# A change to a kernel

A Trainium2 kernel in raw Bass. Each change is traced through the code before it is run; then its result is given, and at the end why.

## The inputs

From the reference program:

~~~python
D_MODEL = 1024
BATCH = 1
SEQ = 512
DEPTH = 1
POOL_WINDOWS = (2, 4, 8, 16)
POOL_GROUPS = 4
POOL_GROUP_DIM = 128
POOL_WIDTH = POOL_GROUPS * POOL_GROUP_DIM
ATTN_HEADS = 8
ATTN_HEAD_DIM = 128
ATTN_WIDTH = ATTN_HEADS * ATTN_HEAD_DIM
KV_DIM = ATTN_HEAD_DIM
IDX_HEADS = 4
IDX_DIM = 64
TOPK_MAX = 256
Q_BLOCK = 128
N_BUCKETS = 32
MAX_DISTANCE = 128
N_MEM = 256
MEM_HEADS = 4
MEM_HEAD_DIM = 128
MEM_WIDTH = MEM_HEADS * MEM_HEAD_DIM
D_FF = -(-8 * D_MODEL // (3 * 256)) * 256
EPS = 1e-6
IN_SPLITS = (POOL_WIDTH, ATTN_WIDTH, KV_DIM, KV_DIM, IDX_HEADS * IDX_DIM, IDX_DIM, IDX_HEADS, D_MODEL, D_MODEL)
IN_WIDTH = sum(IN_SPLITS)
DEPTH_2 = 2
HEAD_DIM = 64
ATTN_WIDTH_2 = D_MODEL
N_Q_HEADS = ATTN_WIDTH_2 // HEAD_DIM
N_KV_HEADS = N_Q_HEADS // 4
Q_PER_KV = N_Q_HEADS // N_KV_HEADS
KV_WIDTH = N_KV_HEADS * HEAD_DIM
WINDOW = 128
ATTN_BLOCK = 128
D_INNER = D_MODEL
SSM_HEAD_DIM = 64
N_SSM_HEADS = D_INNER // SSM_HEAD_DIM
N_SSM_GROUPS = 2
D_STATE = 128
def setup_inputs(seed=0):
    out = dict(first_inputs(seed))
    for name, value in second_inputs(seed + 1).items():
        if name != "x":
            out[name + "_2"] = value
    return out
def setup_inputs(seed=0):
    import zlib
    import numpy as np
    out = dict(_drawn_inputs(seed))
    spreads = {}
    factors = {'norm_mix_post': 3.158,
     'pool_scale': 2.955,
     'norm_mem_pre': 3.69,
     'norm_mem_post': 3.562,
     'norm_ffn_pre': 3.335,
     'norm_ffn_post': 4.828,
     'conv_b_2': 7.653,
     'd_skip_2': 3.964,
     'ssm_norm_w_2': 24.552,
     'sinks_2': 4.912}
    for name, (base, spread) in spreads.items():
        noise = np.random.default_rng([zlib.crc32(name.encode()), seed]).standard_normal(out[name].shape)
        drawn = base * np.exp(spread * noise) if base else spread * noise
        out[name] = __import__('jax').numpy.asarray(drawn.astype(out[name].dtype))
    for name, factor in factors.items():
        out[name] = (out[name] * factor).astype(out[name].dtype)
    return out
~~~

## The kernel

This version passes the check below. Parts that the changes do not touch are left out, as marked.

~~~python
from contextlib import ExitStack
import numpy as np
import concourse.bass as bass
from concourse import mybir
F32 = mybir.dt.float32
F32R = mybir.dt.float32r
I32 = mybir.dt.int32
ALU = mybir.AluOpType
ACT = mybir.ActivationFunctionType
AX = mybir.AxisListType.X
P = 128
T = 512
# ... lines 13 to 52 left out
SIGNALS = (
# ... lines 54 to 57 left out
    "hi", "squared", "rstd", "copied", "relu", "rowed", "exped", "tanhed", "conv_begun",
    "lo", "summed", "scaled", "step", "indexed", "chosen", "masked", "evened", "moved", "gated", "updated",
    "convolved", "decay", "chunked", "merged",
)
class Memory:
    def __init__(self, nc, ctx, ins, out):
# ... lines 64 to 69 left out
        self.bank, self.unit = {}, {}
# ... lines 71 to 88 left out
        self.psum = [ctx.enter_context(nc.psum_tensor(f"bank{b}", [P, T], F32)) for b in range(8)]
# ... lines 90 to 112 left out
        self.vM = at("vM", Z + 4, [P, 2, T])
        self.qM = at("qM", Z + 8, [P, 4, T])
        self.PM = at("PM", Z + 57, [P, 2, 4 * NM])
        self.PMT = at("PMT", Z + 65, [P, 2, 2 * T])
        self.MAH = at("MAH", Z + 73, [P, 4, T], F32R)
        self.MAL = at("MAL", Z + 81, [P, 4, T], F32R)
# ... lines 119 to 229 left out
def tensor_program(e, m, s):
    psum = m.psum
    emptied = {}
    place = {"block": 0, "tile": 0}
    A_hi, A_lo = (lambda k: m.AH[:, k, :]), (lambda k: m.AL[:, k, :])
    def free(b):
        if b in emptied:
            e.wait_ge(*emptied[b])
    def product(o, hi, lo, nk, key, ks=None, cols=P, more=False, need=None, parts="hl"):
        for k in ks or range(nk):
# ... lines 240 to 245 left out
            if "h" in parts:
                w = e.matmul(o, wh, hi(k), start=k == 0, stop=False, skip_group_check=True)
                if b == 0 and u:
                    w.then_inc(*s["unit_read"].add(u - 1))
                w = e.matmul(o, wl, hi(k), start=False, stop=False, skip_group_check=True)
            if "l" in parts:
                w = e.matmul(o, wh, lo(k), start=False, stop=k == nk - 1, skip_group_check=True)
# ... lines 253 to 257 left out
    def next_bank():
        place["tile"] += 1
        return place["tile"] % 2
    def dense(hi, lo, nk, key, reader, n=T, at=None, **how):
        b = m.bank[key] = next_bank() if at is None else at
        free(b)
        product(psum[b][0:how.get("cols", P), 0:n], hi, lo, nk, key, **how)
        emptied[b] = s[reader](*key)
    def group(hi, lo, nk, keys, reader, stage, between=None, before=None):
        m.bank.update((key, 2 + i) for i, key in enumerate(keys))
        for k in range(nk):
            if before:
                before(k)
            e.wait_ge(*s["hi"](*stage, k))
            at = place["block"]
            for i, key in enumerate(keys):
                if k == 0:
                    free(2 + i)
                product(psum[2 + i][:, :], hi, lo, nk, key, ks=[k], more=True, parts="h")
# ... lines 277 to 279 left out
            e.wait_ge(*s["lo"](*stage, k))
            for i, key in enumerate(keys):
                product(psum[2 + i][:, :], hi, lo, nk, key, ks=[k], more=True, parts="l")
        for i, key in enumerate(keys):
            emptied[2 + i] = s[reader](*key)
    def mm(o, l, r, start, stop):
        return e.matmul(o, l, r, start=start, stop=stop, skip_group_check=True)
# ... lines 287 to 289 left out
    def keep_at_work(n):
        free(5)
        for i in range(n):
            mm(psum[5][:, 0:256], m.IDENT, m.CON[:, 0:256], True, True)
    def total(key, n=KD, nt=NT):
        e.wait_ge(*s["summed"](key, n - 2))
        free(7)
        for q in range(nt):
            mm(psum[7][:, q:q + 1], m.SUMS[:, q * P:(q + 1) * P], m.ONEC, q == 0, False)
        e.wait_ge(*s["squared"](key, n - 1))
        for q in range(nt):
            w = mm(psum[7][:, q:q + 1], m.SQ[:, (n - 1) % 2, q * P:(q + 1) * P], m.ONEC, False, True)
        w.then_inc(*s["total"].add(key))
        emptied[7] = s["step"](key, "v")
    def spread(key, slot, c=None, nt=NT):
        c = 36 + 8 * slot if c is None else c
        e.wait_ge(*s["step"](key, "root"))
        free(6)
        for q in range(nt):
            w = mm(psum[6][:, q * P:(q + 1) * P], m.ST[:, c + q:c + q + 1].to_broadcast([P, P]), m.IDENT, q == 0, True)
        w.then_inc(*s["spread"].add(key))
        emptied[6] = s["updated"]("x", key, KD - 1) if key in ("out", "memout", "down") else s["rstd"](key)
    def shifted_total(L, k):
        e.wait_ge(*s["updated"]("z", L, k))
        first = k == KD - 2
        if first:
            free(6)
        for q in range(NT):
            w = mm(psum[6][:, q:q + 1], m.X[:, k, q * P:(q + 1) * P], m.ONEC, first and q == 0, not first)
        if first:
            e.wait_ge(*s["summed"](("ln", L), k))
            free(7)
            src = m.SUMS
        else:
            w.then_inc(*s["total"].add("rest", L))
            emptied[6] = s["step"](("ln", L), "rest")
            e.wait_ge(*s["squared"](("ln", L), k))
            src = m.SQ[:, k % 2, :]
        for q in range(NT):
            w = mm(psum[7][:, q:q + 1], src[:, q * P:(q + 1) * P], m.ONEC, first and q == 0, not first)
        if not first:
            w.then_inc(*s["total"].add(("ln", L)))
            emptied[7] = s["step"](("ln", L), "v")
    def shifted_spread(L, b, c, made, reader):
        e.wait_ge(*s["step"](("ln", L), made))
        free(b)
        for q in range(NT):
            w = mm(psum[b][:, q * P:(q + 1) * P], m.ST[:, c + q:c + q + 1].to_broadcast([P, P]), m.IDENT, q == 0, True)
        w.then_inc(*s["spread"].add(("ln", L), b))
        emptied[b] = reader
    e.wait_ge(*s["zeros"]())
    for i in range(WARM):
        mm(psum[7][:, :], m.UP[:, 0, 0:P], m.UP[:, 0, 0:T], True, True)
# ... lines 343 to 352 left out
    emptied[2] = s["indexed"]("w")
    dense(A_hi, A_lo, KD, ("pool", 0), "scaled")
    e.wait_ge(*s["scaled"]("v"))
    free(5)
# ... lines 357 to 359 left out
    emptied[5] = s["copied"]("v")
    def index_scores(q, heads=range(4)):
# ... lines 362 to 364 left out
        for h in heads:
            half, b = slice(64 * (h % 2), 64 * (h % 2) + 64), 2 + h % 2
            free(b)
            mm(psum[b][:, 0:keys], m.qI[half, h // 2, q * P:(q + 1) * P], m.kI[half, 0:keys], True, True).then_inc(
                *s["scores"].add("index", q, h))
            emptied[b] = s["relu"](q, h)
    index_scores(1)
    for g in range(4):
        if g < 3:
            dense(A_hi, A_lo, KD, ("pool", g + 1), "scaled")
        if g == 0:
            free(4)
            mm(psum[4][0:8, 0:384], m.PAR[0:32, Q_TAB:Q_TAB + 8], m.CON[0:32, C_HOT:C_HOT + 384], True, True).then_inc(
                *s["rows"].add())
            emptied[4] = s["rowed"]()
    def poolgate(j):
        dense(A_hi, A_lo, KD, ("poolgate", j), "gated")
    def pool_part(j):
        dense(lambda k: m.BH[:, 4 + k, :], lambda k: m.BL[:, 4 + k, :], 4, ("a", j), "merged", more=j % 2 == 0,
              need=lambda k: e.wait_ge(*s["lo"]("mixed", k)))
    poolgate(0)
    index_scores(2, (0, 1))
    for g in range(4):
        e.wait_ge(*s["lo"]("pooled", g))
        dense(lambda k: m.BH[:, g, :], lambda k: m.BL[:, g, :], 1, ("mixed", g), "lo", more=g < 3)
# ... lines 390 to 397 left out
        poolgate(j + 1)
        pool_part(j)
        pool_part(j + 1)
    def query(h):
        dense(A_hi, A_lo, KD, ("q", h), "scaled")
    def logits(h):
        t = h % 2
        e.wait_ge(*s["scaled"]("q", h))
        for q, (b, c, last) in ((0, (2, 0, 0)), (2, (2, 128, 1)), (1, (3, 0, 1)), (3, (4, 0, 1))):
            keys = (q + 1) * P
            if c == 0:
                free(b)
            w = mm(psum[b][:, c:c + keys], m.qC[:, t, q * P:(q + 1) * P], m.kT[:, 0:keys], c == 0, True)
            if last:
                w.then_inc(*s["scores"].add("att", h, b))
        for b in (2, 3, 4):
            emptied[b] = s["masked"](h, b)
    def turn_probs(h):
        t = h % 2
        e.wait_ge(*s["evened"](h))
        for b, blocks in ((5, (0,)), (6, (1, 3)), (7, (2,))):
            free(b)
            c = 0
            for kb in blocks:
                for q in range(kb, NT):
                    w = turn(psum[b][:, c:c + P], m.PR[:, t, MASK_AT[q] + kb * P:MASK_AT[q] + (kb + 1) * P])
                    c += P
            w.then_inc(*s["turned"].add("att", h, b))
            emptied[b] = s["moved"](h) if b == 6 else s["copied"]("pt", h, b)
    def weigh_values(h):
        t, b = h % 2, next_bank()
        m.bank["att", h] = b
        e.wait_ge(*s["copied"]("pt", h, 7))
        e.wait_ge(*s["moved"](h))
        free(b)
        for kb in range(NT):
            w = mm(psum[b][:, kb * P:T], m.vTM[:, kb, :], m.PT[:, t, TURN_AT[kb]:TURN_AT[kb] + T - kb * P],
                   kb == 0, kb == NT - 1)
        w.then_inc(*s["values"].add("att", h))
        emptied[b] = s["lo"]("att", h)
    e.wait_ge(*s["copied"]("v"))
    def attgate(j):
        dense(A_hi, A_lo, KD, ("attgate", j), "gated", at=2 + j % 2 if j > 1 else None)
    query(0)
    attgate(0)
    logits(0)
    query(1)
    attgate(1)
    logits(1)
    query(2)
    turn_probs(0)
    weigh_values(0)
    logits(2)
    turn_probs(1)
    for h in range(3, 8):
        query(h)
        weigh_values(h - 2)
        logits(h)
        turn_probs(h - 1)
    attgate(2)
    weigh_values(6)
    turn_probs(7)
    attgate(3)
    weigh_values(7)
    for j in range(KD):
        dense(lambda k: m.BH[:, k, :], lambda k: m.BL[:, k, :], KD, ("b", j), "updated",
              need=lambda k: e.wait_ge(*s["lo"]("att", k)))
        if 0 < j < KD - 3:
            attgate(j + 3)
    group(A_hi, A_lo, KD, [("out", j) for j in range(4)], "copied", ("merged",))
    total("memrows", nt=2)
    for j in range(4, KD):
        dense(A_hi, A_lo, KD, ("out", j), "copied")
    total("out")
    spread("memrows", 0, c=48, nt=2)
    for j in range(4):
        dense(lambda k: m.MH[:, k, :], lambda k: m.ML[:, k, :], KD, ("km", j), "scaled", n=NM,
              need=lambda k: e.wait_ge(*s["lo"]("memrows", k)))
        if j == 1:
            spread("out", 1)
# ... lines 478 to 484 stand in the diff
        e.wait_ge(*split(m, s, u))
        for kk in range(2):
            k = 2 * v + kk
            for t in range(2):
                o, tk, w = psum[vb[t]][:, :], slice(t * P, (t + 1) * P), slice(kk * T, (kk + 1) * T)
                if k == 0:
                    free(vb[t])
                first = mm(o, m.MH[:, k, tk], m.WH[:, u % RING, w], k == 0, False)
                if kk == 0 and t == 0:
                    first.then_inc(*s["unit_read"].add(u - 1))
                mm(o, m.MH[:, k, tk], m.WL[:, u % RING, w], False, False)
                last = mm(o, m.ML[:, k, tk], m.WH[:, u % RING, w], False, k == KD - 1)
                if k == KD - 1:
                    last.then_inc(*s["tile"].add("vm", t))
                    emptied[vb[t]] = s["scaled"]("vm", t)
        place["block"] += BLOCKS
    def mem_logits(h):
        e.wait_ge(*s["scaled"]("qm", h))
        e.wait_ge(*s["scaled"]("km", 3))
        for q in range(NT):
            b = 2 + 2 * (h % 2) + q // 2
            if q % 2 == 0:
                free(b)
            w = mm(psum[b][:, (q % 2) * NM:(q % 2 + 1) * NM], m.qM[:, h, q * P:(q + 1) * P], m.kM[:, h, :],
                   q % 2 == 0, True)
            if q % 2:
                w.then_inc(*s["scores"].add("mem", h, q))
                emptied[b] = s["exped"]("mem", h, q)
    def mem_turn(h):
        t = h % 2
        e.wait_ge(*s["evened"]("mem", h))
        for b in range(2):
            free(b)
            for q in range(NT):
                w = turn(psum[b][:, q * P:(q + 1) * P], m.PM[:, t, q * NM + b * P:q * NM + (b + 1) * P])
            w.then_inc(*s["turned"].add("mem", h, b))
            emptied[b] = s["moved"]("mem", h) if b else s["copied"]("pmt", h)
    def mem_values(h):
# ... lines 523 to 533 stand in the diff
    mem_logits(0)
    value_unit(2)
    mem_logits(1)
    value_unit(3)
    mem_turn(0)
    mem_logits(2)
    mem_values(0)
    mem_turn(1)
    mem_logits(3)
    mem_values(1)
    mem_turn(2)
    def mem_head(k):
        if k == 2:
            mem_turn(3)
        elif k:
            mem_values(2 if k == 1 else 3)
    MA = (lambda k: m.MAH[:, k, :]), (lambda k: m.MAL[:, k, :])
    group(*MA, 4, [("memout", j) for j in range(4)], "copied", ("mematt",), before=mem_head)
    for j in range(4, KD):
        dense(*MA, 4, ("memout", j), "copied", more=j % 2 == 0)
    total("memout")
    keep_at_work(4)
    spread("memout", 1)
    keep_at_work(5)
    group(A_hi, A_lo, KD, [("gate", 0), ("up", 0), ("gate", 1), ("up", 1)], "scaled", ("ffn",),
          between=lambda: total("ffn"))
    spread("ffn", 0)
    for j in range(2, KF):
        dense(A_hi, A_lo, KD, ("gate", j), "scaled")
        dense(A_hi, A_lo, KD, ("up", j), "scaled")
    for j in range(KD):
        dense(lambda k: m.DH[:, k, :], lambda k: m.DL[:, k, :], KF, ("down", j), "copied",
              need=lambda k: e.wait_ge(*s["lo"]("d", k)))
    total("down")
    keep_at_work(4)
    spread("down", 1)
    keep_at_work(5)
    for L in range(2):
        def step_rates():
            b = m.bank["dt", L] = next_bank()
            free(b)
            u = place["block"] // BLOCKS
            e.wait_ge(*s[f"raw{u % RING}"](u))
            for k in range(KD):
                row = 64 * (k % 2)
                w = mm(psum[b][row:row + 64, :], m.RAW[:, u % RING, k * P:k * P + 64], m.X[:, k, :], k < 2, k >= KD - 2)
                if k == 0:
                    w.then_inc(*s["unit_read"].add(u - 1))
            w.then_inc(*s["tile"].add("dt", L))
            m.unit["dt", L] = u
            place["block"] += BLOCKS
            emptied[b] = s["scaled"]("dt", L)
        group(A_hi, A_lo, KD, [("xbc", L, j) for j in range(4)], "convolved", ("layer", L))
        step_rates()
        for i in range(2):
            dense(A_hi, A_lo, KD, ("kw", L, i), "copied")
        for i in range(2):
            dense(A_hi, A_lo, KD, ("vw", L, i), "copied")
        for j in range(4, 12):
            dense(A_hi, A_lo, KD, ("xbc", L, j), "convolved")
            if j == 4:
                for i in range(2):
                    e.wait_ge(*s["copied"]("vw", L, i))
                    free(3 + i)
                    for q in range(NT):
                        w = turn(psum[3 + i][:, q * P:(q + 1) * P], m.vWF[:, i, q * P:(q + 1) * P])
                    w.then_inc(*s["turned"].add("vw", L, i))
                    emptied[3 + i] = s["moved"]("vw", L, i)
            if j == 6:
                e.wait_ge(*s["decay"](L))
                free(2)
                for c in range(NT):
                    c16 = slice(16 * c, 16 * c + 16)
                    w = turn(psum[2][:, c16], m.dtF[0:16, c * P:(c + 1) * P])
                    w = turn(psum[2][:, 64 + 16 * c:80 + 16 * c], m.acF[0:16, c * P:(c + 1) * P])
                    w = mm(psum[2][:, 128 + 16 * c:144 + 16 * c],
                           m.acF[0:16, (c + 1) * P - 1:(c + 1) * P].to_broadcast([16, P]), m.IDENT[0:16, 0:16], True, True)
                w.then_inc(*s["turned"].add("dt", L))
                emptied[2] = s["moved"]("dt", L)
        e.wait_ge(*s["moved"]("vw", L, 1))
        def win_query(c, t):
            dense(A_hi, A_lo, KD, ("qw", L, c, t), "copied")
        def win_logits(c, t):
            e.wait_ge(*s["copied"]("qw", L, c, t))
            for q in (1, 2, 3, 0):
                for hh in range(2):
                    half = slice(64 * hh, 64 * hh + 64)
                    b, c0, n = 2 + 2 * hh + WIN_AT[q] // T, WIN_AT[q] % T, 256 if q else P
                    if c0 == 0:
                        free(b)
                    w = mm(psum[b][:, c0:c0 + n], m.qW[half, t, q * P:(q + 1) * P],
# ... lines 625 to 627 left out
            for hh in range(2):
                for b in (2 + 2 * hh, 3 + 2 * hh):
                    emptied[b] = s["masked"]("win", L, c, t, hh, b)
        def win_turn(c, t):
            for hh in range(2):
                pw = [m.PW[hh][:, WIN_AT[q]:WIN_AT[q] + (256 if q else P)] for q in range(NT)]
                e.wait_ge(*s["exped"]("win", L, c, t, hh))
                for kb in range(NT):
                    b, c0 = 2 + 2 * hh + kb // 2, (kb % 2) * 256
                    if c0 == 0:
                        free(b)
# ... lines 639 to 641 left out
                    if kb % 2:
                        w.then_inc(*s["turned"].add("win", L, c, t, hh, b))
                        emptied[b] = s["copied"]("pwt", L, c, t, hh, b)
        def win_weights(c, t):
            b = m.bank["winweight", L, c, t] = next_bank()
            e.wait_ge(*s["step"]("winweight", L, c, t))
            free(b)
            turn(psum[b][0:8, 0:P], m.ST[:, 48 + 8 * t:56 + 8 * t]).then_inc(*s["turned"].add("winweight", L, c, t))
            emptied[b] = s["moved"]("winweight", L, c, t)
        def win_values(c, t):
            e.wait_ge(*s["copied"]("pwt", L, c, t, 0, 3))
            e.wait_ge(*s["copied"]("pwt", L, c, t, 1, 5))
            free(6)
            for q in range(NT):
                for back in range(2 if q else 1):
                    for hh in range(2):
                        at = (q - 1) * 256 + P if back else q * 256
                        w = mm(psum[6][64 * hh:64 * hh + 64, q * P:(q + 1) * P],
# ... lines 660 to 662 left out
            emptied[6] = s["gated"]("win", L, c, t)
        def gate_half(c, t, part, b):
            if part == 0:
                m.bank["za", L, c, t] = b
                free(b)
            product(psum[b][:, :], A_hi, A_lo, KD, ("za", L, c, t), ks=range(4 * part, 4 * part + 4), more=part == 0)
            emptied[b] = s["gated"]("za", L, c, t)
        def chunk_begin(c):
            ck = slice(c * P, (c + 1) * P)
            b = m.bank["cb", L, c] = next_bank()
            free(b)
            for g in range(2):
                mm(psum[b][:, g * P:(g + 1) * P], m.bF[:, g, ck], m.cF[:, g, ck], g == 0, True)
# ... lines 676 to 678 left out
            emptied[b] = s["copied"]("bt", L, c)
        def chunk_x(c, g):
            b = m.bank["x", L, c, g] = next_bank()
            free(b)
# ... lines 683 to 685 left out
            emptied[b] = s["chunked"]("xdt", L, c, g)
        def chunk_state(c, g):
# ... lines 688 to 691 left out
            free(7)
            mm(psum[7][:, :], m.bT[:, c % 2, g, :], m.XDD[:, :], True, True).then_inc(*s["chunk"].add("state", L, c, g))
            emptied[7] = s["chunked"]("pv", L, c, g)
        def chunk_out(c, g):
            e.wait_ge(*s["chunked"]("mx", L, c, g))
            free(7)
            for h in range(8):
                hd = g * 8 + h
                o = psum[7][64 * (h % 2):64 * (h % 2) + 64, (h // 2) * P:(h // 2 + 1) * P]
                if c:
                    mm(o, m.PV[:, hd * 64:(hd + 1) * 64], m.CEX[:, h, :], h < 2, False)
                w = mm(o, m.XDT[:, hd * 64:(hd + 1) * 64], m.MX[:, h, :], h < 2 and c == 0, True)
            w.then_inc(*s["chunk"].add("y", L, c, g))
            emptied[7] = s["chunked"]("y", L, c, g)
# ... lines 706 to 709 left out
        for c in range(NT):
# ... lines 711 to 722 left out
            zb = next_bank()
# ... lines 724 to 729 left out
            zb = next_bank()
# ... lines 731 to 747 left out
        def two_tiles(ks):
            for k in ks:
                at = place["block"]
                for part in ("hi", "lo"):
                    e.wait_ge(*s[part]("layerout", L, k))
                    place["block"] = at
                    for i in range(2):
                        if k == 0 and part == "hi":
                            free(banks[i])
                        product(psum[banks[i]][:, :], O_hi, O_lo, 2 * KD, ("z", L, i), ks=[k], more=True, parts=part[0])
                        emptied[banks[i]] = s["updated"]("z", L, i)
# ... lines 759 to 765 left out
        def shift():
            e.wait_ge(*s["summed"]("z", L, KD - 3))
            free(6)
            mm(psum[6][:, :], m.CON[:, C_ONE:C_ONE + P], m.SUMS[:, :], True, True).then_inc(*s["total"].add("shift", L))
            emptied[6] = s["rstd"]("shift", L)
        for j, at, between in ((KD - 2, 4, shift), (KD - 1, 2 * KD - 4, lambda: shifted_total(L, KD - 2))):
            key = ("z", L, j)
            b = m.bank[key] = next_bank()
            free(b)
# ... lines 775 to 777 left out
            emptied[b] = s["updated"](*key)
# ... lines 779 to 785 left out
def scalar_program(e, m, s, n_units):
# ... lines 787 to 798 left out
    def copy(o, src, signal, *key, scale=1.0):
        e.activation(o, src, ACT.Copy, scale=scale).then_inc(*s[signal].add(*key))
# ... lines 801 to 806 left out
    def rstd(key, slot, nt=NT):
        e.wait_ge(*s["spread"](key))
        copy(m.RSTD[:, slot, 0:nt * P], m.psum[6][:, 0:nt * P], "rstd", key)
# ... lines 810 to 814 left out
    def x_group(stage, gain, update, first):
        for k in range(KD):
            e.wait_ge(*s["updated"]("x", update, k))
            copy(m.AH[:, k, :], m.X[:, k, :], "hi", stage, k, scale=gain(k))
            square(stage, k, m.X[:, k, :])
            feed_group(first, k)
    def project(stage, Y, j):
        e.wait_ge(*s["tile"](stage, j))
        square(stage, j, bank(stage, j))
        copy(Y[:, j, :], bank(stage, j), "copied", stage, j)
# ... lines 825 to 827 left out
    for k in range(KD):
# ... lines 829 to 831 left out
        copy(m.AH[:, k, :], m.X[:, k, :], "hi", "mix", k, scale=m.PAR[:, Q_MIXPRE + k:Q_MIXPRE + k + 1])
# ... lines 833 to 837 left out
    copy(m.vTM[:, :, :].rearrange("p a b -> p (a b)"), m.psum[5][:, :], "copied", "v")
# ... lines 839 to 849 left out
    for g in range(4):
        e.wait_ge(*s["step"]("pooled", g))
        copy(m.BH[:, g, :], m.UP[:, 1 + g % 2, 16:T + 16], "hi", "pooled", g)
        feed(m.unit["pool", g] + 4)
        if g == 0:
            e.wait_ge(*s["rows"]())
            copy(m.ROW[0:8, :], m.psum[4][0:8, 0:384], "rowed")
# ... lines 857 to 862 left out
    for g in range(4):
        e.wait_ge(*s["tile"]("mixed", g))
        copy(m.BH[:, 4 + g, :], bank("mixed", g), "hi", "mixed", g, scale=m.PAR[:, Q_PSCALE + g:Q_PSCALE + g + 1])
# ... lines 866 to 876 left out
        t = h % 2
        for q in (1, 2, 3, 0):
            pr = m.PR[:, t, MASK_AT[q]:MASK_AT[q] + (q + 1) * P]
            e.wait_ge(*s["step"]("max", h, q))
            e.activation(pr, pr, ACT.Exp, bias=m.ST[:, 4 * t + q:4 * t + q + 1],
                         accum_out=m.ST[:, 8 + 4 * t + q:9 + 4 * t + q]).then_inc(*s["exped"].add("att", h, q))
        feed(m.unit["q", h] + 3)
    def probs_out(h):
        for b, c, n in ((5, TURN_AT[0], 512), (7, TURN_AT[2], 256)):
            e.wait_ge(*s["turned"]("att", h, b))
            copy(m.PT[:, h % 2, c:c + n], m.psum[b][:, 0:n], "copied", "pt", h, b)
    def att_hi(h):
        e.wait_ge(*s["values"]("att", h))
        copy(m.BH[:, h, :], bank("att", h), "hi", "att", h)
    def att_gate(j):
        e.wait_ge(*s["gated"]("attgate", j))
        tanh(m.SQ[:, j % 2, :], m.SQ[:, j % 2, :], "attgate", j)
    att_gate(0)
    feed(m.unit["attgate", 0] + 3)
    for h in range(8):
        if h > 1:
            att_hi(h - 2)
        if h:
            probs_out(h - 1)
        exponents(h)
        if h == 0:
            att_gate(1)
            feed(m.unit["attgate", 1] + 3)
    att_hi(6)
    feed(m.unit["attgate", 2] + 3)
    probs_out(7)
    feed(m.unit["attgate", 2] + 4)
    att_hi(7)
    e.wait_ge(*s["lo"]("att", 7))
    e.dma_start(m.memX[:, :, :], m.ins["mem"]).then_inc(*s["mem"].add())
    feed(m.unit["b", 0] + 3)
    for j in range(2, KD):
        att_gate(j)
        feed(m.unit["b", j - 2] + 4)
    feed(m.unit["b", KD - 1] + 2)
    for k in range(KD):
        e.wait_ge(*s["step"]("merge", k))
        copy(m.AH[:, k, :], m.G[:, k, :], "hi", "merged", k, scale=0.5)
        if k > 5:
            feed(m.unit["b", KD - 1] + k - 3)
    first = m.unit["out", 0] - 3
    e.wait_ge(*s["mem"]())
    for k in range(KD):
        copy(m.MH[:, k, :], m.memX[:, k, :], "hi", "memrows", k, scale=m.PAR[:, Q_MEMKV + k:Q_MEMKV + k + 1])
        if k == 3:
            feed(first + 4)
    feed(first + 5)
    for k in range(KD):
        square("memrows", k, m.memX[:, k, :], nt=2)
    feed(first + 6)
    for j in range(KD):
        if j == 0:
            e.wait_ge(*s["total"]("memrows"))
        project("out", m.G, j)
        if j > 2:
            feed(m.unit["out", j] + (4 if j == 3 else 3))
    rstd("memrows", 0, nt=2)
    feed(m.unit["km", 0] + 3)
    feed(m.unit["km", 3] + 3)
    x_group("mem", lambda k: m.PAR[:, Q_MEMPRE + k:Q_MEMPRE + k + 1], "out", m.unit["qm", 0] - 3)
    rstd("mem", 0)
    vm = m.unit["qm", 0] + 1
    feed(vm + 3)
    def mem_exponents(h):
        t = h % 2
        e.wait_ge(*s["step"]("memmax", h))
        if h > 1:
            e.wait_ge(*s["turned"]("mem", h - 2, 1))
        for q in range(NT):
            b = 2 + 2 * t + q // 2
            e.activation(m.PM[:, t, q * NM:(q + 1) * NM], m.psum[b][:, (q % 2) * NM:(q % 2 + 1) * NM], ACT.Exp,
                         scale=ATT_SCALE, bias=m.ST[:, 4 * t + q:4 * t + q + 1],
                         accum_out=m.ST[:, 8 + 4 * t + q:9 + 4 * t + q]).then_inc(*s["exped"].add("mem", h, q))
    def mem_probs_out(h):
        e.wait_ge(*s["turned"]("mem", h, 0))
# ... lines 957 to 971 stand in the diff
    mem_probs_out(2)
    mem_hi(2)
    feed(vm + 7)
    mem_probs_out(3)
    mem_hi(3)
    feed(vm + 8)
    for j in range(KD):
        project("memout", m.G, j)
        if j in (3, 5):
            feed(m.unit["memout", j] + 4)
    x_group("ffn", lambda k: m.PAR[:, Q_FFNPRE + k:Q_FFNPRE + k + 1], "memout", m.unit["gate", 0] - 3)
    rstd("ffn", 0)
    feed(m.unit["gate", 0] + 4)
    def swish(j):
        e.wait_ge(*s["scaled"]("gate", j))
        tanh(m.SQ[:, j % 2, :], m.HG[:, j % 2, :], "gate", j)
    def d_hi(j):
        e.wait_ge(*s["scaled"]("up", j))
        copy(m.DH[:, j, :], m.HG[:, j % 2, :], "hi", "d", j, scale=0.5)
    swish(0)
    swish(1)
    d_hi(0)
    d_hi(1)
    for j in range(2, KF):
        swish(j)
        feed(m.unit["gate", j] + 3)
        d_hi(j)
        feed(m.unit["up", j] + 3)
    for j in range(KD):
        feed(m.unit["down", j] + 3)
        project("down", m.YF, j)
    for k in range(KD):
        e.wait_ge(*s["updated"]("x", "down", k))
        copy(m.AH[:, k, :], m.X[:, k, :], "hi", "layer", 0, k)
        feed_group(m.unit["down", KD - 1] + 1, k)
    for L in range(2):
        def begin(j):
            e.wait_ge(*s["tile"]("xbc", L, j))
            if j > 1:
                e.wait_ge(*s["step"]("conv", L, j - 2))
            e.activation(m.ACV[:, j % 2, :], bank("xbc", L, j), ACT.Identity,
                         scale=m.LPARS[:, L, L_CW + 4 * j + 3:L_CW + 4 * j + 4],
                         bias=m.LPARS[:, L, L_CB + j:L_CB + j + 1]).then_inc(*s["conv_begun"].add(L, j))
        def conv_gate(j):
            e.wait_ge(*s["convolved"]("xbc", L, j))
            tanh(m.TCV[:, j % 2, :], m.ACV[:, j % 2, :], "conv", L, j, scale=1.0)
        e.wait_ge(*s["step"]("lp", L))
        begin(0)
        feed(m.unit["dt", L] + 3)
        def key_value(name, o, i):
            e.wait_ge(*s["tile"](name, L, i))
            copy(o[:, i, :], bank(name, L, i), "copied", name, L, i)
            feed(m.unit[name, L, i] + 4)
        for j in range(1, 12):
            if j == 4:
                conv_gate(3)
                key_value("kw", m.kW, 1)
                e.wait_ge(*s["step"]("one more", L))
                e.activation(m.dtF[0:16, :], m.DTW[0:16, 2, :], ACT.Ln).then_inc(*s["exped"].add("log", L))
                key_value("vw", m.vWF, 0)
                key_value("vw", m.vWF, 1)
            begin(j)
            if 4 <= j < 11:
                feed(m.unit["xbc", L, j] + 4)
            if j == 3:
                key_value("kw", m.kW, 0)
            if j != 4:
                conv_gate(j - 1)
            if j == 2:
                feed(m.unit["dt", L] + 4)
            if j == 3:
                e.activation(m.ST[0:16, 56:57], m.LPARS[0:16, L, L_ALOG:L_ALOG + 1], ACT.Exp).then_inc(
                    *s["exped"].add("a", L))
                e.wait_ge(*s["step"]("abs", L))
                e.activation(m.DTW[0:16, 1, :], m.DTW[0:16, 1, :], ACT.Exp, scale=-1.0).then_inc(
                    *s["exped"].add("dt", L))
            if j == 9:
                e.wait_ge(*s["step"]("end", L))
                e.activation(m.TM[:, 3, :], m.TM[:, 3, :], ACT.Exp).then_inc(*s["exped"].add("end", L))
                e.activation(m.TM[:, 4, :], m.TM[:, 2, :], ACT.Exp).then_inc(*s["exped"].add("carry", L))
        conv_gate(11)
        feed(m.unit["xbc", L, 11] + 3)
        def win_query(c, t):
            e.wait_ge(*s["tile"]("qw", L, c, t))
            copy(m.qW[:, t, :], bank("qw", L, c, t), "copied", "qw", L, c, t)
            feed(m.unit["qw", L, c, t] + 3)
        def b_turned(c):
            e.wait_ge(*s["chunk"]("cb", L, c))
            e.wait_ge(*s["chunked"]("cbt", L, c))
            copy(m.bT[:, c % 2, :, :].rearrange("p a b -> p (a b)"), bank("cb", L, c)[:, 256:512], "copied", "bt", L, c)
# ... lines 1062 to 1070 left out
        def win_probs_out(c, t):
            for hh in range(2):
                for b, c0, n in ((2 + 2 * hh, 0, 512), (3 + 2 * hh, 512, 384)):
                    e.wait_ge(*s["turned"]("win", L, c, t, hh, b))
                    copy(m.PWT[hh][:, c0:c0 + n], m.psum[b][:, 0:n], "copied", "pwt", L, c, t, hh, b)
# ... lines 1076 to 1108 left out
        def out_hi(k):
# ... lines 1110 to 1112 left out
            copy(out_high(m, k), src, "hi", "layerout", L, k)
# ... lines 1114 to 1142 left out
        copy(m.RSTD[:, 0, :], m.psum[6][:, :], "rstd", "shift", L, scale=1.0 / ((KD - 2) * P))
# ... lines 1144 to 1150 left out
        copy(m.RSTD[:, 1, :], m.psum[6][:, :], "rstd", "rest", L)
        for k in range(KD):
# ... lines 1153 to 1155 left out
            if L == 0:
                e.wait_ge(*s["copied"]("ln", L, k))
                copy(m.AH[:, k, :], m.X[:, k, :], "hi", "layer", 1, k)
                feed_group(m.unit["z", 0, KD - 1] + 1, k)
def vector_program(e, m, s, n_units):
# ... lines 1161 to 1183 left out
    def low(o, src, hi, *key, scale=1.0):
        e.wait_ge(*s["hi"](*key))
        stt(o, src, scale, hi.bitcast(F32), ALU.mult, ALU.subtract).then_inc(*s["lo"].add(*key))
# ... lines 1187 to 1225 left out
    def x_lo(stage, base, k):
        low(m.AL[:, k, :], m.X[:, k, :], m.AH[:, k, :], stage, k, scale=m.PAR[:, base + k:base + k + 1])
# ... lines 1228 to 1301 left out
    for g, win in enumerate(POOL_WINDOWS):
# ... lines 1303 to 1320 left out
        low(m.BL[:, g, :], src[:, N0:N1], m.BH[:, g, :], "pooled", g)
# ... lines 1322 to 1325 left out
    for g in range(4):
        low(m.BL[:, 4 + g, :], bank("mixed", g), m.BH[:, 4 + g, :], "mixed", g,
# ... lines 1328 to 1379 left out
    def att_lo(h):
        low(m.BL[:, h, :], bank("att", h), m.BH[:, h, :], "att", h)
# ... lines 1382 to 1393 left out
    def merged_lo(k):
        low(m.AL[:, k, :], m.G[:, k, :], m.AH[:, k, :], "merged", k, scale=0.5)
# ... lines 1396 to 1410 left out
    feed(m.unit["q", 2] + 1)
    probs_out(0)
    normalise(1)
    feed(m.unit["q", 2] + 2)
    att_lo(0)
    masks(2)
    probs_out(1)
    maxima(2)
    for h in range(3, 8):
        query(h)
        feed(m.unit["q", h] + 2)
        normalise(h - 1)
        att_lo(h - 2)
        masks(h)
        probs_out(h - 1)
        maxima(h)
    normalise(7)
    att_lo(6)
    feed(m.unit["attgate", 2] + 3)
    probs_out(7)
    att_lo(7)
    feed(m.unit["attgate", 2] + 4)
    for j in range(KD):
        if j == 6:
            for k in range(3):
                merged_lo(k)
        merge(j)
        if j < KD - 2:
            att_gate(j + 2)
            feed(m.unit["b", j] + 3)
        elif j == KD - 2:
            feed(m.unit["b", KD - 1] + 2)
            for k in range(3, 6):
                merged_lo(k)
    for k in (6, 7):
        merged_lo(k)
        feed(m.unit["b", KD - 1] + k - 3)
    first = m.unit["out", 0] - 3
    for k in range(KD):
        low(m.ML[:, k, :], m.memX[:, k, :], m.MH[:, k, :], "memrows", k, scale=m.PAR[:, Q_MEMKV + k:Q_MEMKV + k + 1])
    feed(first + 5)
    for k in range(1, KD - 1):
        add_square("memrows", k, nt=2)
    feed(first + 6)
    inverse_root("memrows", 0, EPS1, nt=2, c=48)
    for k in range(1, KD - 1):
        add_square("out", k)
        if k > 2:
            feed(m.unit["out", k] + (4 if k == 3 else 3))
    inverse_root("out", 1, EPS1)
    feed(m.unit["out", KD - 1] + 3)
    e.wait_ge(*s["rstd"]("memrows"))
    for j in range(4):
        scaled(m.kM[:, j, :], bank("km", j)[:, 0:NM], "km", j, by=m.RSTD[:, 0, 0:NM])
        feed(m.unit["km", j] + 3)
    x_group("mem", Q_MEMPRE, "out", m.G, Q_MIXPOST, m.unit["qm", 0] - 3)
    vm = m.unit["qm", 0] + 1
    e.wait_ge(*s["rstd"]("mem"))
    for h in range(4):
        scaled(m.qM[:, h, :], bank("qm", h), "qm", h)
    def mem_logits(h):
        t = h % 2
        mx = ST[:, 4 * t:4 * t + 4]
        for q in (1, 3):
            e.wait_ge(*s["scores"]("mem", h, q))
            e.tensor_reduce(mx[:, q - 1:q + 1], m.psum[2 + 2 * t + q // 2][:, :].rearrange("p (a b) -> p a b", a=2), AX,
                            ALU.max, negate=True).then_inc(*step("memmaxes", h, q))
        after("memmaxes", h, 3)
        e.tensor_scalar(mx, mx, ATT_SCALE, None, ALU.mult, ALU.bypass).then_inc(*step("memmax", h))
    def mem_normalise(h):
        t = h % 2
        den = ST[:, 8 + 4 * t:12 + 4 * t]
        e.wait_ge(*s["exped"]("mem", h, 3))
        e.reciprocal(den, den).then_inc(*step("memweight", h))
        after("memweight", h)
        for q in range(NT):
            pr = m.PM[:, t, q * NM:(q + 1) * NM]
            i = e.tensor_scalar(pr, pr, den[:, q:q + 1], None, ALU.mult, ALU.bypass)
        i.then_inc(*s["evened"].add("mem", h))
    def mem_probs_out(h):
# ... lines 1491 to 1497 stand in the diff
    feed(vm + 4)
    mem_logits(1)
    for t in range(2):
        e.wait_ge(*s["tile"]("vm", t))
        e.tensor_scalar(m.vM[:, t, :], bank("vm", t), ST[:, 48 + t:49 + t], None, ALU.mult, ALU.bypass).then_inc(
            *s["scaled"].add("vm", t))
    mem_probs_out(0)
# ... lines 1505 to 1512 stand in the diff
    mem_lo(1)
    mem_probs_out(2)
    mem_normalise(3)
    mem_lo(2)
    feed(vm + 7)
    mem_probs_out(3)
    mem_lo(3)
    feed(vm + 8)
    for k in range(1, KD - 1):
        add_square("memout", k)
        if k in (3, 5):
            feed(m.unit["memout", k] + 4)
    inverse_root("memout", 1, EPS1)
    x_group("ffn", Q_FFNPRE, "memout", m.G, Q_MEMPOST, m.unit["gate", 0] - 3)
    e.wait_ge(*s["rstd"]("ffn"))
    def gate(j):
        scaled(m.HG[:, j % 2, :], bank("gate", j), "gate", j)
    def up(j):
        hg = m.HG[:, j % 2, :]
        e.wait_ge(*s["tanhed"]("gate", j))
        stt(hg, m.SQ[:, j % 2, :], 1.0, hg, ALU.add, ALU.mult).then_inc(*step("swish", j))
        after("swish", j)
        e.tensor_tensor(hg, hg, R0, ALU.mult).then_inc(*step("swish scaled", j))
        if j > 1:
            feed(m.unit["gate", j] + 3)
        after("swish scaled", j)
        scaled(hg, bank("up", j), "up", j, by=hg)
        e.wait_ge(*s["scaled"]("up", j))
        low(m.DL[:, j, :], hg, m.DH[:, j, :], "d", j, scale=0.5)
        feed(m.unit["up", j] + 3 if j > 1 else m.unit["gate", 0] + 4)
    def layer_parameters():
        e.wait_ge(*s["lpar"]())
        for L in range(2):
            taps, sinks = m.LPARS[:, L, L_CW:L_CW + 60], m.LPARS[:, L, L_SINK:L_SINK + 16]
            e.tensor_scalar(taps, taps, 0.5, None, ALU.mult, ALU.bypass)
            e.tensor_copy(m.SINKB[:, L, :], sinks).then_inc(*step("sinks", L))
            after("sinks", L)
            e.tensor_scalar(sinks, sinks, -8.0, None, ALU.mult, ALU.bypass).then_inc(*step("lp", L))
    gate(0)
    gate(1)
    up(0)
    up(1)
    for j in range(2, KF):
        gate(j)
        up(j)
        if j == 3:
            layer_parameters()
    for k in range(KD):
        feed(m.unit["down", k] + 3)
        if 0 < k < KD - 1:
            add_square("down", k)
    inverse_root("down", 1, EPS1)
    e.wait_ge(*s["spread"]("down"))
    for k in range(KD):
        update("down", m.YF, Q_FFNPOST, k)
        low(m.AL[:, k, :], m.X[:, k, :], m.AH[:, k, :], "layer", 0, k)
        feed_group(m.unit["down", KD - 1] + 1, k)
    for L in range(2):
        LP = m.LPARS[:, L, :]
        def taps(j):
            acc, o = m.ACV[:, j % 2, :], bank("xbc", L, j)
            e.wait_ge(*s["conv_begun"](L, j))
            for tap in (2, 1, 0):
                d = 3 - tap
                c = L_CW + 4 * j + tap
                i = stt(acc[:, d:T], o[:, 0:T - d], LP[:, c:c + 1], acc[:, d:T], ALU.mult, ALU.add)
                if tap:
                    i.then_inc(*step("tap", L, j, tap))
                    after("tap", L, j, tap)
                else:
                    i.then_inc(*s["convolved"].add("xbc", L, j))
        def conv_out(j):
            dst = m.XS[:, j, :] if j < 8 else (m.bF[:, j - 8, :] if j < 10 else m.cF[:, j - 10, :])
            e.wait_ge(*s["tanhed"]("conv", L, j))
            stt(dst, m.TCV[:, j % 2, :], 1.0, m.ACV[:, j % 2, :], ALU.add, ALU.mult).then_inc(*step("conv", L, j))
        v, e1, u, t1 = (m.DTW[0:16, i, :] for i in range(4))
        dt, a16 = m.dtF[0:16, :], ST[0:16, 56:57]
        def decay_steps(n):
            if n == 0:
                stt(e1, v, -1.0, v, ALU.mult, ALU.max).then_inc(*step("abs", L))
# ... lines 1593 to 1788 left out
        def out_lo(k):
            low(m.OL[:, k, :], m.ATT[:, k, :] if k < KD else m.XS[:, k - KD, :], out_high(m, k), "layerout", L, k)
# ... lines 1791 to 1884 left out
        for j in range(KD + 1):
# ... lines 1886 to 1889 left out
            if L == 0 and j:
                low(m.AL[:, j - 1, :], m.X[:, j - 1, :], m.AH[:, j - 1, :], "layer", 1, j - 1)
# ... lines 1892 to 2048 left out
~~~

## The check

Each version is built for the chip and then run in the instruction-level simulator with its race detector on. The run must end, and the outputs must be finite and agree with the reference within bounds. A version can fail by a data race, a semaphore race, a deadlock, NaN or inf, wrong values, a read of memory that it has not written, or a refusal by the build. The simulator fills memory that was never written with NaN and refuses most reads of bytes that still belong to an earlier tile.

## Change 1, to the kernel above

~~~diff
--- before.py
+++ after.py
@@ -478,7 +478,7 @@
     keep_at_work(8)
     group(A_hi, A_lo, KD, [("qm", h) for h in range(4)], "scaled", ("mem",),
           between=lambda: total("mem"))
-    vb = [next_bank(), next_bank()]
+    vb = [6, 7]
     m.bank.update({("vm", 0): vb[0], ("vm", 1): vb[1]})
     def value_unit(v):
         u = place["block"] // BLOCKS
@@ -523,11 +523,12 @@
         e.wait_ge(*s["copied"]("pmt", h))
         e.wait_ge(*s["moved"]("mem", h))
         e.wait_ge(*s["scaled"]("vm", 1))
-        free(6)
+        o = 6 + h % 2
+        free(o)
         for b in range(2):
-            w = mm(psum[6][:, :], m.vM[:, b, h * P:(h + 1) * P], m.PMT[:, h % 2, b * T:(b + 1) * T], b == 0, b == 1)
+            w = mm(psum[o][:, :], m.vM[:, b, h * P:(h + 1) * P], m.PMT[:, h % 2, b * T:(b + 1) * T], b == 0, b == 1)
         w.then_inc(*s["values"].add("mem", h))
-        emptied[6] = s["lo"]("mematt", h)
+        emptied[o] = s["lo"]("mematt", h)
     value_unit(0)
     spread("mem", 0)
     value_unit(1)
@@ -957,15 +958,15 @@
         copy(m.PMT[:, h % 2, 0:T], m.psum[0][:, :], "copied", "pmt", h)
     def mem_hi(h):
         e.wait_ge(*s["values"]("mem", h))
-        copy(m.MAH[:, h, :], m.psum[6][:, :], "hi", "mematt", h)
+        copy(m.MAH[:, h, :], m.psum[6 + h % 2][:, :], "hi", "mematt", h)
     mem_exponents(0)
     feed(vm + 4)
     mem_exponents(1)
     mem_probs_out(0)
     feed(vm + 5)
     mem_exponents(2)
+    mem_probs_out(1)
     mem_hi(0)
-    mem_probs_out(1)
     feed(vm + 6)
     mem_exponents(3)
     mem_hi(1)
@@ -1491,7 +1492,7 @@
         e.wait_ge(*s["turned"]("mem", h, 1))
         e.tensor_copy(m.PMT[:, h % 2, T:2 * T], m.psum[1][:, :]).then_inc(*s["moved"].add("mem", h))
     def mem_lo(h):
-        low(m.MAL[:, h, :], m.psum[6][:, :], m.MAH[:, h, :], "mematt", h)
+        low(m.MAL[:, h, :], m.psum[6 + h % 2][:, :], m.MAH[:, h, :], "mematt", h)
     feed(vm + 3)
     mem_logits(0)
     mem_normalise(0)
@@ -1505,8 +1506,8 @@
     mem_normalise(1)
     mem_logits(2)
     feed(vm + 5)
+    mem_probs_out(1)
     mem_lo(0)
-    mem_probs_out(1)
     mem_normalise(2)
     mem_logits(3)
     feed(vm + 6)
~~~

### Trace

1. The hunks in the diff's order.
 - Tensor, `vb = [6, 7]`: the memory value tiles ("vm", 0) and ("vm", 1) move from the rotating banks 0/1 to banks 6 and 7. Two `next_bank()` calls go.
 - Tensor, `mem_values`: the output bank becomes `o = 6 + h % 2`, with `free(o)` and `emptied[o]`.
 - Scalar, `mem_hi`: reads `m.psum[6 + h % 2]`, and `mem_probs_out(1)` now precedes `mem_hi(0)`.
 - Vector, `mem_lo`: reads `m.psum[6 + h % 2]`.
 - Vector, order: `mem_probs_out(1)` now precedes `mem_lo(0)`.

2. Bank rotation. `next_bank` adds 1 to `place["tile"]` and returns it modulo 2. Removing two calls leaves the parity as before, so later dense tiles alternate 0/1 in the same order. `m.bank` holds 6 and 7 for the vm keys, and the vector reads them through `bank("vm", t)`. The names agree.

3. Entry into the vm tiles. `value_unit(0)` runs k = 0 and 1.
 - At k = 0, t = 0: `free(vb[0])` is `free(6)`. The last printed user of bank 6 is `spread("out", 1)`, which set `emptied[6] = s["updated"]("x", "out", 7)`, so the old contents are finished with.
 - At k = 0, t = 1: `free(7)` waits on `step("mem", "v")`, set by `total("mem")`, which the group called as `between`. That is also an adequate release.
 - The first matmul has start = `k == 0`. Stop comes only at `k == KD - 1`, k = 7, in `value_unit(3)`. The assignment `emptied[vb[t]] = s["scaled"]("vm", t)` also happens only at k = 7.
 Banks 6 and 7 therefore hold open partial sums from value_unit(0) to value_unit(3).

4. What runs on those banks between the units? The order is `value_unit(0)`, `spread("mem", 0)`, `value_unit(1)`, `mem_logits(0)`, `value_unit(2)`, `mem_logits(1)`, `value_unit(3)`. `mem_logits` uses `2 + 2 * (h % 2) + q // 2`, banks 2 to 5. `spread` is fixed to bank 6: `free(6)`, then four matmuls into `psum[6][:, q * P:(q + 1) * P]`, start at q = 0. Question: does `free(6)` hold the spread off the open vm tile? `emptied[6]` is still `updated("x", "out", 7)`, already met in step 3. It does not.

5. Effect on the data. After value_unit(0), bank 6 holds the k = 0, 1 sum for keys 0..127. The spread's q = 0 matmul clears the written bits of the whole bank on all four quadrants and overwrites columns 0..127. Its q = 1..3 matmuls find clear bits and overwrite columns 128..511. By the Trainium skill's page on PSUM, `first_mm` clears a whole 2 KiB bank per written quadrant, and a second group's start discards the first group's sum. The k = 0, 1 contribution is lost, and value_unit(1) with start False at k = 2 adds onto the spread of the root. ("vm", 0) ends as that spread plus the sum over k = 2..7. Bank 7 is untouched by the spread, so ("vm", 1) is intact.

6. Ordering of the reader of that spread. The scalar's `rstd("mem", 0)` does `e.wait_ge(*s["spread"](key))` then `copy(m.RSTD[:, slot, 0:nt * P], m.psum[6][:, 0:nt * P], "rstd", key)`, a read of all 512 columns of bank 6. `spread` sets `emptied[6] = s["rstd"]("mem")`, but the next PE writer, `value_unit(1)`, calls `free(vb[t])` only when k == 0. Its k values are 2 and 3, so no free is executed.

7. Could another wait of `value_unit(1)` stand in? Its only wait is `e.wait_ge(*split(m, s, u))`, for ring unit vm + 1. The scalar's last printed feed before `rstd("mem", 0)` lies in `x_group`, through `feed_group`; after rstd comes `feed(vm + 3)`. The group takes 32 blocks; at two k per unit (value_unit advances one unit for two k of four column blocks each) that is four units, matching `first = unit["qm", 0] - 3`. Feeding reached first + 2 by `feed(m.unit["km", 3] + 3)`, and the group stage carries it to first + 6 = vm + 2. The feed bodies are left out, but the numbering places vm + 1 before the rstd copy and only vm + 3 after it. Unit 1 therefore does not wait for that copy.

8. The machine's course: the last spread matmul increments, the scalar begins its copy of bank 6, and PE goes straight on to the k = 2 matmul into `psum[6]`. These are a PE write and an ACT read of the same bytes with nothing ordering them. The same PSUM page says this pairing on one bank and quadrant raises a collision and that the hardware does not arbitrate. The fault of step 6 is thus an unordered access as well as a broken sum.

9. `mem_values` banks. h = 0: `free(6)` is scaled("vm", 0). h = 1: `free(7)` is scaled("vm", 1). h = 2: `free(6)` is lo("mematt", 0). h = 3: `free(7)` is lo("mematt", 1). `low` waits for hi of the same h before subtracting, so lo also covers the scalar's read. Later `total("memout")` does `free(7)` on lo("mematt", 3), and `spread("memout", 1)` does `free(6)` on lo("mematt", 2). All closed.

10. `mem_turn` on banks 0 and 1. With vm gone from them, h = 0 frees the km tiles, emptied by `scaled`. h = 1 frees on copied("pmt", 0) and moved("mem", 0). Sound.

11. Does the reorder cause a circle? Scalar and vector `mem_probs_out(1)` need turned("mem", 1). PE reaches it after `mem_logits(2)` and `mem_values(0)`, and those need exped 0, copied/moved 0 and scaled("vm", 1), all issued earlier. Nothing before `mem_turn(1)` needs hi(0) or lo(0). `mem_values(1)` uses bank 7 and does not need lo(0) either. PMT slot 1 is first written for h = 1; slot 0 is rewritten for h = 2 only after turned("mem", 2), which follows mem_values(0) on PE, whose matmuls complete in program order. No circle.

12. Weighing. The later bank alternation and the reorder hold. The fault is `spread("mem", 0)` landing in bank 6 inside the open vm accumulation. The unordered ACT copy against value_unit(1)'s PE writes is met at once, on any schedule that the detector examines by ordering. The wrong ("vm", 0) values would show only in the final comparison. The forecast is a data race on PSUM bank 6, with wrong values behind it.

Verdict before the run: it fails with a data race (chance of passing: 2 in 100).

### Result

The version failed with a data race.

~~~text
PsumBankConflict: PSUM bank conflict (core 0): Activation READ(bank6) and the earlier PE WRITE(bank6) both use PSUM bank 6, partitions 0-31, and nothing orders them: the earlier instruction is PE instruction #1716 and engine Activation is only synchronized with PE instructions through #1707.
Prior Instruction I-2291 :  PE Matmult out=[dt.float32@bank6_set:[[512, 128], [1, 512]]] in=[dt.float32r@WH_51_set+3584:[[4096, 128], [1, 512]], dt.float32r@ML_87_set+768:[[2048, 128], [1, 128]]] start_tensor_calc=False stop_tensor_calc=False tile_size=(128, 128) tile_position=(0, 0) 
Current Instruction I-9519 : ACT Activation wait:S[s_spread]>=4 out=[dt.float32@RSTD_57_set:[[1024, 128], [1, 512]]] in=[dt.float32@bank6_set:[[512, 128], [1, 512]], 0, 1, 0] func=ActivationFunctionType.Copy  update:S[s_rstd]++1
~~~

## Trying a fix

Steps 6 to 8 found this fault. I-9519 is `rstd("mem", 0)`'s copy. PE is known through #1707, the last spread matmul. #1716, I-2291, is the ninth after it: `value_unit(1)`, k = 3, t = 0, matching `ML` offset 768 = 3 * 256. Spreading before `value_unit(0)` cures step 5 too.

~~~diff
--- before.py
+++ after.py
@@ -530,6 +530,6 @@
         w.then_inc(*s["values"].add("mem", h))
         emptied[o] = s["lo"]("mematt", h)
+    spread("mem", 0)
     value_unit(0)
-    spread("mem", 0)
     value_unit(1)
     mem_logits(0)
~~~

`value_unit(0)` now meets `rstd("mem")` at `free(6)` before it opens the sum, and no other group enters banks 6 or 7 until `scaled`. The risk is a deadlock if a left-out feed before the root needs `value_unit(0)`'s `unit_read`. The `WH` row of 4096 suggests four ring slots, and the "ffn" group is already followed directly by its spread, so a deadlock is unlikely. Chance of passing: 90 in 100.

The patched version passed the check.

The run confirms that the moved `spread("mem", 0)` closes the conflict and builds no deadlock; the patched version was not run on a chip. It cures the fault: `value_unit(0)` meets `rstd("mem")` at `free(6)`, so the sum opens after the copy. It gives up issuing `value_unit(0)` while the root is made, and keeps both banks and both reorders. The forecast's deadlock risk rested on left-out feed lines.

## Why change 1 failed

The deciding rule is that two engines on one PSUM bank and quadrant need an order. It comes from the message and from the Trainium skill's PSUM page, by which such a collision is an error with wrong read data on the chip. Before the change the memory value tiles lay in banks 0 and 1. Bank 6 then held the spread alone until `mem_values(0)`, whose `free(6)` waited for `rstd("mem")`.

The trace in hindsight. The forecast was right. Step 6 decided it: the skipped `free` leaves `rstd("mem", 0)` without an order against `value_unit(1)`. Step 7 rested on left-out feed bodies for when weights arrive; the message settles the part that matters, since `value_unit(1)` did not wait for that copy. Step 5's lost partial sum never reached the comparison of outputs, because the conflict stopped the version first. The patched version lacks both: the spread is written and copied out before ("vm", 0) opens in bank 6.

To carry over. When an accumulation that stays open across several calls moves to a fixed PSUM bank, list every fixed-bank user issued between its first and last matmul, and check whether the `free` is reached on the continuing calls or only at k = 0.
